# A change to a kernel

A Trainium2 kernel in raw Bass. Each change is traced through the code before it is run; then its result is given, and at the end why.

## The inputs

From the reference program:

~~~python
D_MODEL = 1024
BATCH = 1
SEQ = 512
DEPTH = 1
CONV_WIDTH = 512
CONV_KERNEL = 31
N_HEADS = 8
HEAD_K = 64
HEAD_V = 64
KEY_DIM = N_HEADS * HEAD_K
VAL_DIM = N_HEADS * HEAD_V
SHORT_CONV = 4
CHUNK = 64
N_GROUPS = 4
EXPERTS_PER_GROUP = 8
N_EXPERTS = N_GROUPS * EXPERTS_PER_GROUP
TOP_K = 2
D_EXPERT = 256
EPS = 1e-6
IN_SPLITS = (2 * CONV_WIDTH, KEY_DIM, KEY_DIM, VAL_DIM, VAL_DIM, N_HEADS, N_HEADS, D_MODEL, D_MODEL)
D_IN = 2 * CONV_WIDTH + 2 * KEY_DIM + 2 * VAL_DIM + 2 * N_HEADS + 2 * D_MODEL
kernel_name = 'hybrid_conformer_gdn_hiermoe'
_drawn_inputs = setup_inputs
def setup_inputs(seed: int = 0) -> dict:
    key = jax.random.key(seed)
    ks = jax.random.split(key, 24)
    L = DEPTH
    def nrm(k, shape, scale):
        return jax.random.normal(k, shape, dtype=jnp.float32) * scale
    def gain(k, shape):
        return 1.0 + 0.01 * jax.random.normal(k, shape, dtype=jnp.float32)
    dt = jnp.exp(jax.random.uniform(ks[12], (L, N_HEADS), minval=np.log(1e-3), maxval=np.log(1e-1)))
    return {
        'x': nrm(ks[0], (BATCH, SEQ, D_MODEL), 1.0),
        'norm_mix_gain': gain(ks[1], (L, D_MODEL)),
        'w_in': nrm(ks[2], (L, D_MODEL, D_IN), D_MODEL ** -0.5),
        'conv_dw_w': nrm(ks[3], (L, CONV_KERNEL, CONV_WIDTH), CONV_KERNEL ** -0.5),
        'conv_dw_b': nrm(ks[4], (L, CONV_WIDTH), 0.01),
        'conv_ln_gain': gain(ks[5], (L, CONV_WIDTH)),
        'conv_ln_bias': nrm(ks[6], (L, CONV_WIDTH), 0.01),
        'w_conv_out': nrm(ks[7], (L, CONV_WIDTH, D_MODEL), CONV_WIDTH ** -0.5),
        'gdn_conv_w': nrm(ks[8], (L, SHORT_CONV, 2 * KEY_DIM + VAL_DIM), SHORT_CONV ** -0.5),
        'gdn_a_log': jnp.log(jax.random.uniform(ks[9], (L, N_HEADS), minval=1.0, maxval=16.0)),
        'gdn_dt_bias': jnp.log(jnp.expm1(dt)),
        'gdn_norm_gain': gain(ks[10], (L, HEAD_V)),
        'w_gdn_out': nrm(ks[11], (L, VAL_DIM, D_MODEL), VAL_DIM ** -0.5),
        'w_out': nrm(ks[13], (L, D_MODEL, D_MODEL), D_MODEL ** -0.5),
        'norm_ffn_gain': gain(ks[14], (L, D_MODEL)),
        'w_router_group': nrm(ks[15], (L, D_MODEL, N_GROUPS), D_MODEL ** -0.5),
        'b_router_group': nrm(ks[16], (L, N_GROUPS), 0.01),
        'w_router_expert': nrm(ks[17], (L, D_MODEL, N_EXPERTS), D_MODEL ** -0.5),
        'b_router_expert': nrm(ks[18], (L, N_EXPERTS), 0.01),
        'w_expert_gate': nrm(ks[19], (L, N_EXPERTS, D_MODEL, D_EXPERT), D_MODEL ** -0.5),
        'w_expert_up': nrm(ks[20], (L, N_EXPERTS, D_MODEL, D_EXPERT), D_MODEL ** -0.5),
        'w_expert_down': nrm(ks[21], (L, N_EXPERTS, D_EXPERT, D_MODEL), D_EXPERT ** -0.5),
        'final_norm_gain': gain(ks[22], (D_MODEL,)),
    }
def setup_inputs(seed=0):
    import zlib
    import numpy as np
    out = dict(_drawn_inputs(seed))
    spreads = {}
    factors = {'norm_mix_gain': 3.958,
     'conv_dw_b': 3.702,
     'conv_ln_gain': 5.928,
     'conv_ln_bias': 6.505,
     'gdn_norm_gain': 3.866,
     'norm_ffn_gain': 3.301,
     'b_router_group': 5.264,
     'b_router_expert': 3.43,
     'final_norm_gain': 5.655}
    for name, (base, spread) in spreads.items():
        noise = np.random.default_rng([zlib.crc32(name.encode()), seed]).standard_normal(out[name].shape)
        drawn = base * np.exp(spread * noise) if base else spread * noise
        out[name] = __import__('jax').numpy.asarray(drawn.astype(out[name].dtype))
    for name, factor in factors.items():
        out[name] = (out[name] * factor).astype(out[name].dtype)
    return out
~~~

## The kernel

This version passes the check below. Parts that the changes do not touch are left out, as marked.

~~~python
from contextlib import ExitStack
import concourse.bass as bass
from concourse import mybir
F32 = mybir.dt.float32
FR = mybir.dt.float32r
I32 = mybir.dt.int32
ACT = mybir.ActivationFunctionType
ALU = mybir.AluOpType
AX = mybir.AxisListType
P = 128
EPS = 1e-6
NEG = -1e30
# ... lines 13 to 19 left out
    def tell(self, ins, name, by=1):
        ins.then_inc(self[name], by)
        self.count[name] = self.count.get(name, 0) + by
        return self.count[name]
def hybrid_layer(nc, a, out, h2_rows, y_rows, h2T_keep, CAP):
    _, T, D = a["x"].shape
    KT = D // P
    NT = T // P
    CW = a["w_conv_out"].shape[1]
    TAPS = a["conv_dw_w"].shape[1]
# ... lines 30 to 32 left out
    DK = VD // H
    NP = H // 2
    ST = a["gdn_conv_w"].shape[1]
    NG = a["w_router_group"].shape[2]
    NE = a["w_router_expert"].shape[2]
# ... lines 38 to 40 left out
    HALF = 512
    NH2 = D // HALF
    WSLOT = KT * HALF
# ... lines 44 to 59 left out
    NR = NG + NE
# ... lines 61 to 66 left out
    with ExitStack() as ctx:
        S = Signals(nc, ctx)
        tell = S.tell
        def wait(eng, name, n):
            if not isinstance(n, int) or n > 0:
                eng.wait_ge(S[name], n)
# ... lines 73 to 91 left out
        R_HT = take(KT * T)
        R_RING = take(3 * WSLOT)
# ... lines 94 to 102 left out
        R_UP = take(CF * (T + TAPS - 1))
        R_ACC = take(CF * T)
        R_TMP = take(4 * T)
        def parts(name, off, *shape, dt=FR):
# ... lines 107 to 109 left out
            with ExitStack() as below:
                if off > 0:
                    below.enter_context(nc.sbuf_tensor(f"{name}_below", [P, off], F32))
# ... lines 113 to 137 left out
        R_ONE = R_E0 + JE * CAP
        ones_r, triu_r = parts("ones_r", R_ONE, P), parts("triu_r", R_ONE + P, P)
# ... lines 140 to 143 left out
        x1 = at(R_HT, NT, D)
# ... lines 145 to 176 left out
        ident = at(take(P), P)
        triu = at(take(P), P)
        triu_s = at(take(P), P)
        tril_s = at(take(P), P)
        ones = at(take(P), P)
# ... lines 182 to 192 left out
        g1 = at(take(KT), KT)
# ... lines 194 to 203 left out
        epsb = at(take(1), 1)
# ... lines 205 to 208 left out
        sm = {n: at(take(NT), NT) for n in ("ss1", "r1", "ss2", "r2", "ss3", "r3", "gm", "gs", "gp", "m1", "m2", "w1",
                                            "w2", "tt", "p1", "p2", "s1", "s2", "v1", "v2", "ix", "mx")}
# ... lines 211 to 213 left out
        wg, wu = ([w[:, i, :, :] for w in wgu] for i in range(2))
        wd = [at(o + 2 * EPART, JE, D) for o in slot_at]
        assert slot_at[-1] + ESLOT <= R_ZG and EPART == JE * D
        R_Y = R_ZG
        ysb = [at(R_Y + i * D, D) for i in range(2)]
# ... lines 219 to 224 stand in the diff
        wr_wide = [at(R_S2 + 2 * D + k * NR, NL) for k in range(KT)]
        o2 = R_S2 + 2 * D + KT * NR + NL - NR
        assert o2 + D <= R_RING + 3 * WSLOT
        R_HE = (R_UP + 3 * D, R_MASK)
# ... lines 229 to 233 left out
        h2T = at(R_RING + WSLOT, KT, T)
        h2T_all = at(slot_at[5], KT, T)
        h2 = at(R_UP, NT, D)
        rt = R_TMP
        NRT = NT * NE
        def rte(i):
            return at(rt + i * NRT, NT, NE)
        lg = at(rt + 10 * NRT, NT, NR)
# ... lines 242 to 245 left out
        R_SORT = R_Y + 2 * NT * CAP + 4 * NRT
        tie_row, key_row, above, perm, on_diag, wide_row = (at(R_SORT + i * NE, NE) for i in range(6))
        rank_of = key_row
        tie_col, e_col, half_col, key_col, rank = (at(R_SORT + 6 * NE + i, 1) for i in range(5))
# ... lines 250 to 255 left out
        ohg = at(rt + 10 * NRT + NT * NR, NT, NG)
        dg = at(rt + 10 * NRT + NT * NR + NT * NG, NT, NG)
        rbias = at(rt + 10 * NRT + NT * NR + 2 * NT * NG, NR)
        descg = at(rt + 10 * NRT + NT * NR + 2 * NT * NG + NR, NT, NG)
        ovf = at(rt + 10 * NRT + NT * NR + 3 * NT * NG + NR, 2)
        e0 = rt + 10 * NRT + NT * NR + 3 * NT * NG + NR + 2
# ... lines 262 to 269 left out
        KH = KT // 2
# ... lines 271 to 275 left out
        bank = [ctx.enter_context(nc.psum_tensor(f"bank{i}", [P, 512], F32))[:, :] for i in range(8)]
# ... lines 277 to 309 left out
        def bc(ap, shape):
            return ap.to_broadcast(shape)
# ... lines 312 to 315 left out
        jobs = {}
# ... lines 317 to 359 left out
        def _(pe):
            used = [None] * 8
            order = list(range(8))
            held = []
            def begin(name, freed_by, b=None):
                if b is None:
                    b = next(i for i in order if i not in held)
                order.remove(b)
                order.append(b)
                if used[b] is not None:
                    wait(pe, *used[b])
                used[b] = freed_by
                jobs[name] = [b, None, None]
                return bank[b]
            def end(ins, name, fam):
                n = tell(ins, fam)
                jobs[name][1:] = [fam, n]
# ... lines 377 to 646 left out
            def scan_gate():
                half, m = halves.pop(0)
# ... lines 649 to 655 left out
            for c in range(NT):
# ... lines 657 to 676 left out
                end(ins, ("VN", c), "scan_mm")
                scan_gate()
                wait(pe, "vn_ready", c + 1)
                if c < NT - 1:
                    b = begin(("DS", c), ("S_ready", 2 * c + 2))
# ... lines 682 to 685 left out
                    end(ins, ("DS", c), "scan_mm")
                b = begin(("OV", c), ("ov_read", c + 1))
# ... lines 688 to 691 left out
                end(ins, ("OV", c), "OV_mm")
# ... lines 693 to 699 left out
            for m in range(KT):
                b = begin(("yc", m), ("yc_ready", m + 1))
# ... lines 702 to 705 left out
                end(ins, ("yc", m), "yc_mm")
# ... lines 707 to 710 left out
            wait(pe, "o_ready", NT + 1)
            for m in range(KT):
                b = begin(("yd", m), ("yc_ready", KT + m + 1))
                wait(pe, "b_lo", KT + m + 1)
                for f in range(NP):
# ... lines 716 to 748 stand in the diff
                    for m in range(KT):
                        if c == 0:
                            wait(pe, "w_lo_v", NPC + 4 * p + m // 2 + 1)
                        if c == 0 and p == 0:
                            wait(pe, "br_lo", CF + m + 1)
# ... lines 754 to 767 stand in the diff
            hot = Mx_r.rearrange("p c n -> p (c n)")
            pe.matmul(b[:, 0:NT * NE], triu_r, hot, start=True, stop=False)
            for d in range(1, NT):
                ins = pe.matmul(b[:, d * NE:NT * NE], ones_r, hot[:, 0:(NT - d) * NE], start=False, stop=(d == NT - 1))
            end(ins, "rank", "route_mm")
            b = begin("count", ("keys", 1), 5)
            for c in range(NT):
                pe.matmul(b[:, 0:NE], ones, Mx_r[:, c, :].bitcast(F32), start=(c == 0), stop=(c == NT - 1))
            for c in range(NT):
                ins = pe.matmul(b[0:NE, NE:NE + 1], Mx_r[:, c, :].bitcast(F32), ones[:, 0:1], start=(c == 0), stop=(c == NT - 1))
            end(ins, "count", "route_mm")
            b = begin("rows", ("perm_ready", 3), 4)
            for i in range(2 * NT):
                if i % NT == 0:
                    wait(pe, "M_onehot", 3 + i // NT)
# ... lines 783 to 785 left out
            end(ins, "rows", "route_mm")
            b = begin("order", ("sorted", 2), 5)
            wait(pe, "perm_ready", 2)
            pe.matmul(b[0:1, 0:NE], e_col[0:NE, :], perm[0:NE, :], start=True, stop=True)
            ins = pe.matmul(b[:, NE:2 * NE], ones[0:NE, :], on_diag[0:NE, :], start=True, stop=True)
            end(ins, "order", "route_mm")
            b = begin("rows_e", ("perm_ready", 5), 6)
            wait(pe, "perm_ready", 3)
            for q in range(2):
                ins = pe.transpose(b[0:NE, q * CAP:(q + 1) * CAP], rows_r[0:CAP, q, :], ident[0:CAP, 0:CAP])
            end(ins, "rows_e", "route_mm")
            b = begin("sorted", ("sorted", 8), 7)
# ... lines 798 to 807 left out
            end(ins, "sorted", "route_mm")
# ... lines 809 to 892 left out
            with pe.If(fv > 0):
# ... lines 894 to 899 left out
                wait(pe, "h2T_ready", 2 * NT - 1 + KT)
                with pe.Fori(0, NE) as e:
# ... lines 902 to 909 left out
                    for c in range(NT):
                        for hf in range(NH2):
                            if c == 0 and hf == 0:
                                pe.wait_ge(S["ov_hid"], e * JE + JE + 1)
                            pe.wait_ge(S["ov_acc"], e * 2 * NT + c * NH2 + hf + 1)
# ... lines 915 to 919 left out
        def ready(eng, name):
            b, fam, n = jobs[name]
            wait(eng, fam, n)
            return bank[b]
        @block.sync
        def _(sp):
# ... lines 926 to 928 left out
            sp.dma_start(g1, a["norm_mix_gain"][0].rearrange("(p k) -> p k", k=KT)).then_inc(S["ld_small"], 16)
# ... lines 930 to 974 left out
            wait(sp, *jobs[("VN", NT - 1)][1:])
# ... lines 976 to 981 left out
            for c in range(NT):
                sp.dma_start(x1[:, c, :], xv[c]).then_inc(S[f"ld_x{c}"], 16)
# ... lines 984 to 992 left out
                sp.dma_start(wd[j], wde[e]).then_inc(S[f"ld_d{j}"], 16)
            fixed = {e: HOME.index(e) for e in range(NFIX)}
            expert_dn(fixed[2], 2)
            expert_gu(fixed[3], 3, (0,))
# ... lines 997 to 1004 stand in the diff
            expert_dn(fixed[3], 3)
            expert_gu(fixed[5], 5, (1,))
            expert_dn(fixed[5], 5)
            for c in range(NT - 1):
                wait(sp, "h2_ready", c + 1)
                sp.dma_start(h2_rows[c * P:(c + 1) * P, :], h2[:, c, :]).then_inc(S["st_h2"], 16)
            wait(sp, "wo_mm", 2 * NT)
            expert_gu(fixed[5], 5, (0,))
            expert_gu(fixed[2], 2)
            wait(sp, "h2_ready", NT + 1)
            sp.dma_start(h2_rows[(NT - 1) * P:NT * P, :], h2[:, NT - 1, :]).then_inc(S["st_h2"], 16)
            expert_gu(fixed[0], 0)
            expert_gu(fixed[4], 4)
            expert_dn(fixed[4], 4)
            wait(sp, *jobs["logits"][1:])
            expert_dn(fixed[0], 0)
            wait(sp, "ld_h0", 16)
            expert_gu(fixed[1], 1)
            expert_dn(fixed[1], 1)
            wait(sp, "sorted", 1)
            for s in steps[NFIX:]:
                o = 0 if s == EXTRA else col_of[s]
# ... lines 1027 to 1033 left out
            sp.dma_start(gain3, a["final_norm_gain"].partition_broadcast(P)).then_inc(S["ld_part2"], 16)
# ... lines 1035 to 1051 left out
            for c in range(NT):
                wait(sp, "out_ready", c + 1)
                sp.dma_start(ov[c], x1[:, c, :]).then_inc(S["st_out"], 16)
            wait(sp, "st_out", 16 * NT)
        @block.gpsimd
        def _(gp):
            n_chain = [0]
            def link(ins):
                n_chain[0] += 1
                ins.then_inc(S["pool_chain"], 1)
                gp.wait_ge(S["pool_chain"], n_chain[0])
# ... lines 1063 to 1069 left out
            sel(ident, ones, [[1, P]], 0, -1, ALU.is_equal).then_inc(S["consts"], 1)
            sel(triu, ones, [[1, P]], 0, -1).then_inc(S["consts"], 1)
            sel(triu_s, ones, [[1, P]], -1, -1).then_inc(S["consts"], 1)
            sel(tril_s, ones, [[-1, P]], -1, 1).then_inc(S["consts"], 1)
# ... lines 1074 to 1147 left out
            gp.dma_start(rbias[:, 0:NG], a["b_router_group"][0].partition_broadcast(P)).then_inc(S["ld_rbias"], 16)
            gp.dma_start(rbias[:, NG:NR], a["b_router_expert"][0].partition_broadcast(P)).then_inc(S["ld_rbias"], 16)
            gp.memset(at(o2 - (NL - NR), NL - NR), 0.0).then_inc(S["rconst"], 1)
            gp.iota(desc, [[0, NT], [-1, NE]], NE, 0, allow_small_or_imprecise_dtypes=True).then_inc(S["rconst"], 1)
            gp.iota(descg, [[0, NT], [-1, NG]], NG, 0, allow_small_or_imprecise_dtypes=True).then_inc(S["rconst"], 1)
            gp.iota(rank_row, [[1, CAP]], 0, 0, allow_small_or_imprecise_dtypes=True).then_inc(S["rconst"], 1)
            gp.iota(code_c[:, 0, :, :], [[0, 2], [P, NT]], 1, 1, allow_small_or_imprecise_dtypes=True)\
                .then_inc(S["rconst"], 1)
            gp.iota(code_c[:, 1, :, :], [[T, 2], [P, NT]], 1, 1, allow_small_or_imprecise_dtypes=True)\
                .then_inc(S["rconst"], 1)
# ... lines 1158 to 1160 left out
            sel(half_col, half_col, [[0, 1]], -HP, 1, fill=-2.0).then_inc(S["rconst"], 1)
            gp.iota(e_col, [[0, 1]], 0, 1, allow_small_or_imprecise_dtypes=True).then_inc(S["rconst"], 1)
            link(gp.iota(tie_row, [[-1, NE]], NE - 1, 0, allow_small_or_imprecise_dtypes=True))
            gp.iota(tie_row[:, 0:NFIX], [[-1, NFIX]], first, 0, allow_small_or_imprecise_dtypes=True)\
                .then_inc(S["rconst"], 1)
# ... lines 1166 to 1169 left out
            gp.tensor_tensor(tie_col, tie_col, rank, ALU.add).then_inc(S["rconst"], 1)
# ... lines 1171 to 1210 left out
        def _(act):
            def copy(dst, src, fam, **kw):
                return tell(act.activation(dst, src, ACT.Copy, **kw), fam)
            for c in range(NT):
                act.wait_ge(S[f"ld_x{c}"], 16)
                act.activation(at(R_QK + c * D, D), xs[:, c, :], ACT.Square,
                               accum_out=sm["ss1"][:, c:c + 1]).then_inc(S["ss"], 1)
                act.wait_ge(S["ss"], c + 1)
                if c == 0:
                    act.wait_ge(S["eps_ready"], 1)
                act.activation(sm["ss1"][:, c:c + 1], sm["ss1"][:, c:c + 1], ACT.Sqrt, scale=1.0 / D,
                               bias=epsb).then_inc(S["norms"], 1)
# ... lines 1223 to 1225 left out
            def hi_part(s):
                wait(act, *arrived[s // NPC])
                if slot_user(s) is not None:
                    wait(act, *jobs[("w", slot_user(s))])
                act.activation(as_raw(w_hi[pslot(s)], s), raw(s), ACT.Copy).then_inc(S["w_hi"], 1)
            act.wait_ge(S["ld_small"], 96)
            act.activation(ab_hi, wab, ACT.Copy).then_inc(S["h_hi"], 1)
# ... lines 1233 to 1235 left out
            def softplus():
# ... lines 1237 to 1241 left out
                act.activation(sp_a, sp_a, ACT.Exp, scale=-1.0).then_inc(S["sp"], 1)
                act.wait_ge(S["sp"], 3)
                act.activation(sp_a, sp_a, ACT.Ln, bias=1.0).then_inc(S["sp"], 1)
# ... lines 1245 to 1249 left out
            def squares(n):
# ... lines 1251 to 1253 left out
                act.activation(sq[n % 2], (kT, qT)[n // NP][:, n % NP, :], ACT.Square).then_inc(S["sq_ready"], 1)
            def head_norms(n):
                act.wait_ge(S["ss_mm"], NP * n + NP)
                src = bank[jobs["ss"][0]][:, n * SC:(n + 1) * SC]
                dst, scale, bias = ((nk, 1.0, epsb), (nq, float(DK), epsb64))[n]
# ... lines 1259 to 1299 left out
            def gbc(h):
                if h >= GRP:
                    wait(act, "G_mm", h - GRP + 1)
                for c in range(NT):
                    act.activation(gb[h % GRP][:, c, :], tril_s, ACT.Copy, scale=gt[:, c, h:h + 1]).then_inc(S["gb_ready"], 1)
# ... lines 1305 to 1390 left out
            def square(i):
# ... lines 1392 to 1394 left out
                act.activation(lsq[i % 2], acc[:, i, :], ACT.Square).then_inc(S["lsq_ready"], 1)
# ... lines 1396 to 1426 left out
            def branch_hi(i):
# ... lines 1428 to 1430 left out
                act.activation(b_hi[i % 2], branch_raw(i), ACT.Copy).then_inc(S["b_hi"], 1)
            for c in range(NT):
                gate_c(2 * c)
                if c == NT - 1:
                    wait(act, *jobs[("KS", NT - 1)][1:])
# ... lines 1436 to 1440 left out
                act.activation(o_s, o_t, ACT.Square).then_inc(S["osq"], 1)
                act.wait_ge(S["oss"], c + 1)
                act.activation(ors[:, c, :], oss[:, c, :], ACT.Sqrt, scale=1.0 / DK, bias=epsb).then_inc(S["osq"], 1)
                if c < 2:
                    for i in (2 * c, 2 * c + 1):
                        act.wait_ge(S["xc_ready"], CF + i + 1)
                        o = i * (TAPS + 3)
                        act.activation(acc[:, i, :], acc[:, i, :], ACT.Silu, scale=par[:, o + TAPS + 1:o + TAPS + 2],
                                       bias=par[:, o + TAPS + 2:o + TAPS + 3]).then_inc(S["u_ready"], 1)
                        act.wait_ge(S["u_ready"], i + 1)
                        act.activation(u_hi[:, i, :], acc[:, i, :], ACT.Copy).then_inc(S["br_hi"], 1)
                gate_c(2 * c + 1)
            def wo_high(hf, q):
                wait(act, *arrived[cidx[f"wo{hf}"]])
                ks = slice(2 * q, 2 * q + 2)
                act.activation(wo_hi[hf][q // 2][:, 2 * (q % 2):2 * (q % 2) + 2, :],
                               at(place[cidx[f"wo{hf}"]], KT, HALF)[:, ks, :], ACT.Copy).then_inc(S["w_hi"], 1)
            def y_high(m):
                act.wait_ge(S["y_ready"], m + 1)
                act.activation(y_hi[2 * m // KT][:, m % (KT // 2), :], yT[:, m, :], ACT.Copy).then_inc(S["br_hi"], 1)
# ... lines 1461 to 1463 left out
            act.activation(o_hi.rearrange("p f (c n) -> p f c n", c=NT), oT, ACT.Copy).then_inc(S["br_hi"], 1)
# ... lines 1465 to 1481 left out
            y_high(KT - 1)
            wait(act, "yd_mm", KT)
            for q in range(4):
                wo_high(0, q)
# ... lines 1486 to 1507 stand in the diff
            act.activation(sm["tt"], sm["tt"], ACT.Exp).then_inc(S["route_exp"], 1)
            def heT_copy(g):
                wait(act, "ex_tr", g + 2 if g > 0 else 1)
                if g in ring_of and ring_of[g] >= 2:
# ... lines 1512 to 1514 left out
                for half in range(2):
                    if g == 0 and half == 1:
                        ins.then_inc(S["heT"], 1)
                        wait(act, "ex_tr", 2)
                    ins = act.activation(dst[:, half * KH:(half + 1) * KH, :],
                                         bank[half][:, 0:KH * n].rearrange("p (k n) -> p k n", k=KH), ACT.Copy)
                ins.then_inc(S["heT"], 1)
            def ex_silu(i):
                wait(act, "ex_gu", i + 1)
                wait(act, "ex_hid", i)
                o, n = bank[2 + i % 2], rows_of(steps[i])
# ... lines 1526 to 1530 left out
            def hidT_copy(i):
# ... lines 1532 to 1535 left out
                act.activation(dst, bank[4][:, 0:JE * rows_of(s)].rearrange("p (m n) -> p m n", m=JE), ACT.Copy)\
                    .then_inc(S["hidT"], 1)
            def ex_y(i):
                wait(act, f"st_y{i % 2}", 16 * (i // 2))
                n = rows_of(steps[i])
                if steps[i] in BROAD:
                    for hf in range(NH2):
                        wait(act, "ex_d", outs(i - 1) + hf + 1)
                        act.activation(ysb[i % 2][0:n, hf * HALF:(hf + 1) * HALF], bank[6 + hf][0:n, :], ACT.Copy)\
                            .then_inc(S["ex_y"], 1)
                else:
                    wait(act, "ex_d", outs(i))
                    act.activation(ysb[i % 2][:, 0:HALF], bank[6 + i % 2][:], ACT.Copy).then_inc(S["ex_y"], 1)
# ... lines 1549 to 1551 left out
            for i, s in enumerate(steps):
# ... lines 1553 to 1562 left out
            with act.If(fv > 0):
                for k in range(KT):
                    act.wait_ge(S["h2T_again"], k + 1)
                    act.activation(h2T_all[:, k, :], bank[k][:], ACT.Copy).then_inc(S["h2T_ready"], 1)
                with act.Fori(0, NE) as e:
                    for m in range(JE):
                        act.wait_ge(S["ex_gu"], 2 * (e * JE + m) + NSTEP + 1)
                        act.wait_ge(S["ov_hid"], e * JE + m + 1)
                        act.activation(osil, bank[0][:], ACT.Silu).then_inc(S["ex_sil"], 1)
# ... lines 1572 to 1580 stand in the diff
        def _(v):
            n_chain = [0]
            def link(ins):
                n_chain[0] += 1
                ins.then_inc(S["dve_chain"], 1)
                v.wait_ge(S["dve_chain"], n_chain[0])
            TT, TS, STT = v.tensor_tensor, v.tensor_scalar, v.scalar_tensor_tensor
            link(v.memset(epsb, EPS))
            v.memset(epsb64, EPS * DK).then_inc(S["eps_ready"], 1)
            for c in range(NT):
                v.wait_ge(S["norms"], c + 1)
                link(v.reciprocal(sm["r1"][:, c:c + 1], sm["ss1"][:, c:c + 1]))
                TS(xs[:, c, :], xs[:, c, :], sm["r1"][:, c:c + 1], None, ALU.mult).then_inc(S["xs_ready"], 1)
            v.wait_ge(S["ld_small"], 96)
            for k in range(KT):
                src = ready(v, ("hT", k))
                v.wait_ge(S["h_hi"], k + 1)
                tell(STT(out=h_lo[:, k, :], in0=src[:], scalar=g1[:, k:k + 1], in1=h_hi[:, k, :].bitcast(F32),
# ... lines 1599 to 1609 left out
            def dw(n):
                for _ in range(n):
# ... lines 1612 to 1615 left out
                    prev = bank[dw_bank[i % 2]][:]
                    into = prev if t < TAPS - 1 else acc[:, i, :]
                    if t == 0:
                        if i >= 2:
                            v.wait_ge(S["dw_done"], i - 1)
                        ins = TS(into, upad[:, i, 0:T], par[:, o:o + 1], par[:, o + TAPS:o + TAPS + 1], ALU.mult,
# ... lines 1622 to 1668 left out
            TT(gt, sp_b, bc(alog.unsqueeze(1), [P, NT, H]), ALU.mult).then_inc(S["y_sp"], 1)
# ... lines 1670 to 1699 left out
            def decayed(h):
                kk = ready(v, ("KK", h))
# ... lines 1702 to 1793 left out
            for c in range(NT):
# ... lines 1795 to 1835 left out
                v.tensor_reduce(oss[:, c, :], heads(o_s), AX.X, ALU.add).then_inc(S["oss"], 1)
                if c > 0:
                    gated(c - 1)
            def wo_low(hf, q):
                v.wait_ge(S["w_hi"], LAST_PIECE + 1 + 4 * (1 - hf) + q + 1)
                ks = slice(2 * q, 2 * q + 2)
                half = slice(2 * (q % 2), 2 * (q % 2) + 2)
                TT(wo_lo[hf][q // 2][:, half, :], at(place[cidx[f"wo{hf}"]], KT, HALF)[:, ks, :],
                   wo_hi[hf][q // 2][:, half, :].bitcast(F32), ALU.subtract)\
# ... lines 1845 to 1863 left out
            for m_ in range(KT):
                src = ready(v, ("yd", m_))
                tell(TT(sig[1][:, m_, :], sig[1][:, m_, :], src[:], ALU.mult), "yc_ready")
                v.wait_ge(S["yc_ready"], KT + m_ + 1)
                TT(yT[:, m_, :], yT[:, m_, :], sig[1][:, m_, :], ALU.add).then_inc(S["y_ready"], 1)
                if m_ > 0:
                    y_low(m_ - 1)
# ... lines 1871 to 1877 stand in the diff
                xx = x1[:, c, hf * HALF:(hf + 1) * HALF]
                tell(TT(xx, xx, src[:], ALU.add), "x1_ready")
# ... lines 1880 to 1903 stand in the diff
            def first_max(dst, x, n, dsc, mx):
                link(v.tensor_reduce(sm[mx], x, AX.X, ALU.max))
                link(TT(dst, x, col(mx, n), ALU.is_equal))
                link(TT(dst, dst, dsc, ALU.mult))
                link(v.tensor_reduce(sm["ix"], dst, AX.X, ALU.max))
                link(TT(dst, dst, col("ix", n), ALU.is_equal))
            glog, elog = lg[:, :, 0:NG], lg[:, :, NG:NR]
            first_max(ohg, glog, NG, descg, "gm")
            TT(dg, glog, col("gm", NG), ALU.subtract).then_inc(S["route_dif"], 1)
            link(TS(ohg, ohg, -NEG, NEG, ALU.mult, ALU.add))
            link(TT(le.rearrange("p c (g e) -> p c g e", g=NG), elog.rearrange("p c (g e) -> p c g e", g=NG),
                    bc(ohg.unsqueeze(3), [P, NT, NG, EG]), ALU.add))
            first_max(oh1, le, NE, desc, "m1")
            link(STT(out=rtmp, in0=oh1, scalar=4 * NEG, in1=le, op0=ALU.mult, op1=ALU.add))
            first_max(oh2, rtmp, NE, desc, "m2")
            TT(Mx_r, oh1, oh2, ALU.add).then_inc(S["M_onehot"], 1)
            for r, oh in enumerate((oh1, oh2)):
                for q in range(2):
                    TT(codes[:, r, :, q, :], oh, bc(code_c[:, q, r, :].unsqueeze(2), [P, NT, NE]), ALU.mult)\
                        .then_inc(S["codes"], 1)
            TT(sm["tt"], sm["m2"], sm["m1"], ALU.subtract).then_inc(S["route_dif"], 1)
            v.wait_ge(S["route_exp"], 1)
            link(v.tensor_reduce(sm["gs"], dg, AX.X, ALU.add))
            v.wait_ge(S["route_exp"], 2)
            link(TS(sm["gp"], sm["tt"], 1.0, None, ALU.add))
            link(TT(sm["gp"], sm["gp"], sm["gs"], ALU.mult))
            link(v.reciprocal(sm["w1"], sm["gp"]))
            link(TT(sm["w2"], sm["w1"], sm["tt"], ALU.mult))
            src = ready(v, "rank")
            tell(v.tensor_copy(pos.rearrange("p a b -> p (a b)"), src[:, 0:NT * NE]), "routed")
            v.wait_ge(S["routed"], 2)
            v.wait_ge(S["M_onehot"], 2)
            v.wait_ge(S["codes"], 4)
            for r, oh in enumerate((oh1, oh2)):
                tmp, pr = (rtmp, rtmp2)[r], f"p{r + 1}"
                link(TT(tmp, oh, pos, ALU.mult))
                link(v.tensor_reduce(sm[pr], tmp, AX.X, ALU.add))
                for c in range(NT):
                    ins = TS(row_of[:, r, c, :], rank_row, sm[pr][:, c:c + 1], None, ALU.is_equal)
                    if c == NT - 1:
                        ins.then_inc(S["M_onehot"], 1)
# ... lines 1945 to 1953 stand in the diff
            link(v.tensor_reduce(rank[0:NE, :], above[0:NE, :], AX.X, ALU.add))
            TS(perm[0:NE, :], rank_row[0:NE, 0:NE], rank[0:NE, :], None, ALU.is_equal).then_inc(S["perm_ready"], 1)
            TS(on_diag[0:NE, :], ident[0:NE, 0:NE], rank[0:NE, :], None, ALU.mult).then_inc(S["perm_ready"], 1)
            def row_index(codes_of, tmp):
                link(TS(tmp, codes_of, 0.0, NO_ROW, ALU.is_equal, ALU.mult))
                link(STT(out=tmp, in0=codes_of, scalar=-1.0, in1=tmp, op0=ALU.add, op1=ALU.add))
            def half_index(codes_of, tmp):
                link(TS(tmp, codes_of, 0.0, NO_ROW, ALU.is_equal, ALU.mult))
                link(STT(out=tmp, in0=codes_of, scalar=2.0, in1=tmp, op0=ALU.mult, op1=ALU.add))
# ... lines 1963 to 1974 left out
            v.tensor_copy(both_e[0:NE], bc(o[:, :, 0:NARROW].unsqueeze(2), [NE, 2, 2, NARROW])).then_inc(S["perm_ready"], 1)
# ... lines 1976 to 1980 left out
            link(TS(tmp, tmp, half_col, None, ALU.add))
# ... lines 1982 to 1992 left out
            for i, members in enumerate((low, high)):
# ... lines 1994 to 2000 left out
            TS(wide_row, rank_of, float(NW), rest, ALU.is_lt, ALU.mult).then_inc(S["sorted"], 1)
# ... lines 2002 to 2014 left out
            for r, (oh, w) in enumerate(((oh1, "w1"), (oh2, "w2"))):
# ... lines 2016 to 2021 left out
                else:
                    link(TT(rtmp, oh, col("ix", NE), ALU.mult))
                    link(TT(cov, cov, rtmp, ALU.add))
            link(TT(sm["mx"], sm["v1"], sm["v2"], ALU.add))
            link(TS(sm["mx"], sm["mx"], -1.0, 2.0, ALU.mult, ALU.add))
            v.tensor_reduce(ovf[:, 0:1], sm["mx"], AX.X, ALU.add).then_inc(S["route_dif"], 1)
            for i, s in enumerate(steps):
                wait(v, "ex_sil", i + 1)
                wait(v, "ex_ht", i)
                o, n = bank[2 + i % 2], rows_of(s)
# ... lines 2032 to 2040 left out
            with v.If(fv > 0):
# ... lines 2042 to 2047 left out
                with v.Fori(0, NE) as e:
                    for m in range(JE):
                        v.wait_ge(S["ex_gu"], 2 * (e * JE + m) + NSTEP + 2)
                        v.wait_ge(S["ex_sil"], e * JE + m + NSTEP + 1)
                        TT(ohid[:, m, :], osil, bank[1][:], ALU.mult).then_inc(S["ov_hid"], 1)
                    for c in range(NT):
                        for hf in range(NH2):
                            v.wait_ge(S["ex_d"], e * 2 * NT + c * NH2 + hf + outs(NSTEP - 1) + 1)
                            xx = x1[:, c, hf * HALF:(hf + 1) * HALF]
                            ins = STT(out=xx, in0=bank[2][:], scalar=cov[:, c, 0:1], in1=xx, op0=ALU.mult, op1=ALU.add)
                            ins.then_inc(S["ov_acc"], 1)
                    v.tensor_copy(rtmp[:, :, 0:NE - 1], cov[:, :, 1:NE]).then_inc(S["ov_shift"], 1)
                    v.wait_ge(S["ov_shift"], e * 2 + 2)
                    v.tensor_copy(cov[:, :, 0:NE - 1], rtmp[:, :, 0:NE - 1]).then_inc(S["ov_shift"], 1)
# ... lines 2062 to 2068 stand in the diff
                STT(out=x1[:, c, :], in0=x1[:, c, :], scalar=sm["gm"][:, c:c + 1], in1=gain3, op0=ALU.mult,
                    op1=ALU.mult).then_inc(S["out_ready"], 1)
            for c in range(NT):
                v.wait_ge(S[f"ld_x{c}"], 48)
                for r in range(2):
                    ins = STT(out=x1[:, c, :], in0=gath[c][:, r, :], scalar=sm[f"w{r + 1}"][:, c:c + 1], in1=x1[:, c, :],
                              op0=ALU.mult, op1=ALU.add)
# ... lines 2076 to 2082 left out
_INS = ['x', 'norm_mix_gain', 'w_in', 'conv_dw_w', 'conv_dw_b', 'conv_ln_gain', 'conv_ln_bias', 'w_conv_out',
        'gdn_conv_w', 'gdn_a_log', 'gdn_dt_bias', 'gdn_norm_gain', 'w_gdn_out', 'w_out', 'norm_ffn_gain',
        'w_router_group', 'b_router_group', 'w_router_expert', 'b_router_expert', 'w_expert_gate', 'w_expert_up',
# ... lines 2086 to 2105 left out
~~~

## The check

Each version is built for the chip and then run in the instruction-level simulator with its race detector on. The run must end, and the outputs must be finite and agree with the reference within bounds. A version can fail by a data race, a semaphore race, a deadlock, NaN or inf, wrong values, a read of memory that it has not written, or a refusal by the build. The simulator fills memory that was never written with NaN and refuses most reads of bytes that still belong to an earlier tile.

## Change 1, to the kernel above

~~~diff
--- before.py
+++ after.py
@@ -219,6 +219,7 @@
         R_S2 = R_RING + 2 * WSLOT
         assert R_Y + 2 * D <= R_UP
         gain2 = at(R_S2, D)
+        gcol = g1
         gain3 = at(slot_at[HOME[3]], D)
         wr = at(R_S2 + 2 * D, KT, NR)
         NL = 64
@@ -716,33 +717,31 @@
                     ins = split_product(b[:], (b_hi[m % 2][:, f, :], b_lo[m % 2][:, f, :]),
                                         (o_hi[:, f, :], o_lo[:, :, f, :]), f == 0, f == NP - 1)
                 end(ins, ("yd", m), "yd_mm")
-            def normed(c):
-                return "h2_ready", c + 1 + (c == NT - 1)
             def copied(c, half):
-                if (c, half) == (NT - 2, 0):
-                    return "h2_ready", NT
-                return "h2T_ready", 2 * c + half + (c < NT - 2)
-            def h2_tile(c):
-                for half in range(2):
-                    b = begin(("h2T", c, half), copied(c, half))
-                    wait(pe, *normed(c))
-                    for k in range(4):
-                        ins = pe.transpose(b[:, k * P:(k + 1) * P],
-                                           h2[:, c, :].rearrange("p (q k) -> p k q", k=KT)[:, 4 * half + k, :], ident)
-                    end(ins, ("h2T", c, half), "route_mm")
-            def logits_tile(c):
-                if c == 0:
+                if half == 1:
+                    return "h2T_ready", c + 1
+                return ("h2T_ready", NT + c + 1) if c < NT - 1 else ("h2_ready", NT)
+            def turn(c, half):
+                b = begin(("xT", c, half), copied(c, half))
+                wait(pe, "x1_ready", (1 - half) * NT + c + 1)
+                for k in range(KH):
+                    kk = half * KH + k
+                    ins = pe.transpose(b[:, k * P:(k + 1) * P], x1[:, c, kk * P:(kk + 1) * P], ident)
+                end(ins, ("xT", c, half), "route_mm")
+            def logits_half(c, half):
+                if c == 0 and half == 1:
                     begin("logits", ("routed", 1))
                     held.append(jobs["logits"][0])
-                    wait(pe, "ld_part2", 48)
+                    wait(pe, "wr_ready", 1)
                     wait(pe, "rconst", 1)
                 b = bank[jobs["logits"][0]]
-                for k in range(KT):
-                    if k % KH == 0:
-                        wait(pe, *copied(c, k // KH))
+                wait(pe, *copied(c, half))
+                for k in range(half * KH, half * KH + KH):
                     ins = pe.matmul(b[:, c * NL:(c + 1) * NL], h2T[:, k, c * P:(c + 1) * P], wr_wide[k],
-                                    start=(k == 0), stop=(k == KT - 1))
-                end(ins, "logits", "route_mm")
+                                    start=(k == KH), stop=(k == KH - 1))
+                if half == 0:
+                    end(ins, "logits", "route_mm")
+                    jobs["logits", c] = list(jobs["logits"])
             for p, hf in enumerate((1, 0)):
                 for c in range(NT):
                     b = begin(("wo", c, hf), ("x1_ready", p * NT + c + 1))
@@ -754,14 +753,15 @@
                         i, k = divmod(m, KT // 2)
                         ins = split_product(b[:], [y[i][:, k, c * P:(c + 1) * P] for y in (y_hi, y_lo)],
                                             [w[hf][i][:, k, :] for w in (wo_hi, wo_lo)], m == 0, m == KT - 1)
+                        if m == 2 and (p, c) != (0, 0):
+                            turn((c - 1) % NT, 1 if p == 0 or c == 0 else 0)
+                        if m == 6 and p == 1 and c > 0:
+                            logits_half(c - 1, 1)
+                            logits_half(c - 1, 0)
                     end(ins, ("wo", c, hf), "wo_mm")
-                    if p == 1 and c > 0:
-                        h2_tile(c - 1)
-                    if p == 1 and c > 1:
-                        logits_tile(c - 2)
-            logits_tile(NT - 2)
-            h2_tile(NT - 1)
-            logits_tile(NT - 1)
+            logits_half(NT - 1, 1)
+            turn(NT - 1, 0)
+            logits_half(NT - 1, 0)
             held.clear()
             b = begin("rank", ("routed", 2))
             wait(pe, "M_onehot", 2)
@@ -997,8 +997,9 @@
             wait(sp, "b_lo", KT)
             load(cidx["wo0"])
             sp.dma_start(gain2, a["norm_ffn_gain"][0].partition_broadcast(P)).then_inc(S["ld_part2"], 16)
-            sp.dma_start(wr[:, :, 0:NG], a["w_router_group"][0].rearrange("(p k) n -> p k n", k=KT)).then_inc(S["ld_part2"], 16)
-            sp.dma_start(wr[:, :, NG:NR], a["w_router_expert"][0].rearrange("(p k) n -> p k n", k=KT)).then_inc(S["ld_part2"], 16)
+            sp.dma_start(wr[:, :, 0:NG], a["w_router_group"][0].rearrange("(k p) n -> p k n", p=P)).then_inc(S["ld_part2"], 16)
+            sp.dma_start(wr[:, :, NG:NR], a["w_router_expert"][0].rearrange("(k p) n -> p k n", p=P)).then_inc(S["ld_part2"], 16)
+            sp.dma_start(gcol, a["norm_ffn_gain"][0].rearrange("(k p) -> p k", p=P), allow_slow_non_contiguous=True).then_inc(S["ld_part2"], 16)
             wait(sp, "yd_mm", KT)
             expert_gu(fixed[3], 3, (1,))
             wait(sp, "wo_mm", NT)
@@ -1486,22 +1487,26 @@
             junk = at(o2, D)
             act.wait_ge(S["yc_mm"], KT)
             act.wait_ge(S["yc_ready"], 2 * KT)
-            def h2T_copy(c):
-                for half in range(1 if c == NT - 2 else 0, 2):
-                    tell(act.activation(h2T[:, 4 * half:4 * half + 4, c * P:(c + 1) * P],
-                                        ready(act, ("h2T", c, half)).rearrange("p (k n) -> p k n", k=4), ACT.Copy),
-                         "h2T_ready")
-            for c in range(NT):
-                act.wait_ge(S["x1_ready"], NT + c + 1)
-                if c > 0:
-                    act.wait_ge(S["ss"], NT + c)
-                act.activation(junk, x1[:, c, :], ACT.Square, accum_out=sm["ss2"][:, c:c + 1]).then_inc(S["ss"], 1)
-                act.wait_ge(S["ss"], NT + c + 1)
-                act.activation(sm["ss2"][:, c:c + 1], sm["ss2"][:, c:c + 1], ACT.Sqrt, scale=1.0 / D,
-                               bias=epsb).then_inc(S["rms"], 1)
-                if c > 0:
-                    h2T_copy(c - 1)
-            h2T_copy(NT - 1)
+            def xT_copy(c, half):
+                tell(act.activation(h2T[:, KH * half:KH * half + KH, c * P:(c + 1) * P],
+                                    ready(act, ("xT", c, half)).rearrange("p (k n) -> p k n", k=KH), ACT.Copy),
+                     "h2T_ready")
+            for p, (hf, part) in enumerate(((1, "s1"), (0, "ss2"))):
+                for c in range(NT):
+                    act.wait_ge(S["x1_ready"], p * NT + c + 1)
+                    if p + c > 0:
+                        act.wait_ge(S["ss"], (p + 1) * NT + c)
+                    act.activation(junk[:, 0:HALF], x1[:, c, hf * HALF:(hf + 1) * HALF], ACT.Square,
+                                   accum_out=sm[part][:, c:c + 1]).then_inc(S["ss"], 1)
+                    if p == 1:
+                        act.wait_ge(S["ss"], 2 * NT + c + 1)
+                        if c == 0:
+                            act.wait_ge(S["x1_ready"], NT + 1)
+                            act.wait_ge(S["half_ss"], 1)
+                        act.activation(sm["ss2"][:, c:c + 1], sm["ss2"][:, c:c + 1], ACT.Sqrt, scale=1.0 / D,
+                                       bias=sm["s2"][:, c:c + 1]).then_inc(S["rms"], 1)
+                    if (p, c) != (1, NT - 1):
+                        xT_copy(c, hf)
             act.wait_ge(S["route_dif"], 1)
             act.activation(dg, dg, ACT.Exp).then_inc(S["route_exp"], 1)
             act.wait_ge(S["route_dif"], 2)
@@ -1572,9 +1577,9 @@
             for c in range(NT):
                 act.wait_ge(S["x2_ready"], c + 1)
                 if c > 0:
-                    act.wait_ge(S["ss"], 2 * NT + c)
+                    act.wait_ge(S["ss"], 3 * NT + c)
                 act.activation(at(R_UP, D), x1[:, c, :], ACT.Square, accum_out=sm["ss3"][:, c:c + 1]).then_inc(S["ss"], 1)
-                act.wait_ge(S["ss"], 2 * NT + c + 1)
+                act.wait_ge(S["ss"], 3 * NT + c + 1)
                 act.activation(sm["r3"][:, c:c + 1], sm["ss3"][:, c:c + 1], ACT.Sqrt, scale=1.0 / D,
                                bias=epsb).then_inc(S["rms"], 1)
         @block.vector
@@ -1871,7 +1876,8 @@
             y_low(KT - 1)
             for q in range(4):
                 wo_low(0, q)
-            v.wait_ge(S["ld_part2"], 48)
+            v.wait_ge(S["ld_part2"], 64)
+            TT(wr, wr, bc(gcol.unsqueeze(2), [P, KT, NR]), ALU.mult).then_inc(S["wr_ready"], 1)
             v.wait_ge(S["yc_mm"], KT)
             def add_half(c, hf):
                 src = ready(v, ("wo", c, hf))
@@ -1880,24 +1886,31 @@
             for c in range(NT):
                 v.wait_ge(S[f"ld_x{c}"], 32)
                 add_half(c, 1)
+            v.wait_ge(S["ss"], 2 * NT)
+            TS(sm["s2"], sm["s1"], 1.0 / D, EPS, ALU.mult, ALU.add).then_inc(S["half_ss"], 1)
+            v.tensor_copy(ones_r, ones)
+            v.tensor_copy(triu_r, triu_s).then_inc(S["M_onehot"], 1)
+            v.wait_ge(S["ld_rbias"], 32)
+            v.wait_ge(S["rconst"], 10)
+            def logits_of(c):
+                b, fam, n = jobs["logits", c]
+                wait(v, fam, n)
+                return STT(out=lg[:, c, :], in0=bank[b][:, c * NL:c * NL + NR], scalar=sm["r2"][:, c:c + 1], in1=rbias,
+                           op0=ALU.mult, op1=ALU.add)
             for c in range(NT):
+                if c > 0:
+                    logits_of(c - 1)
                 add_half(c, 0)
                 if c == NT - 1:
-                    src = ready(v, ("h2T", NT - 2, 0))
-                    v.tensor_copy(h2T[:, 0:KH, (NT - 2) * P:(NT - 1) * P], src.rearrange("p (k n) -> p k n", k=KH))\
+                    src = ready(v, ("xT", c, 0))
+                    v.tensor_copy(h2T[:, 0:KH, c * P:(c + 1) * P], src.rearrange("p (k n) -> p k n", k=KH))\
                         .then_inc(S["h2_ready"], 1)
                 v.wait_ge(S["rms"], c + 1)
                 link(v.reciprocal(sm["r2"][:, c:c + 1], sm["ss2"][:, c:c + 1]))
                 v.wait_ge(S["x1_ready"], NT + c + 1)
                 STT(out=h2[:, c, :], in0=x1[:, c, :], scalar=sm["r2"][:, c:c + 1], in1=gain2, op0=ALU.mult,
                     op1=ALU.mult).then_inc(S["h2_ready"], 1)
-            v.tensor_copy(ones_r, ones)
-            v.tensor_copy(triu_r, triu_s).then_inc(S["M_onehot"], 1)
-            v.wait_ge(S["ld_rbias"], 32)
-            v.wait_ge(S["rconst"], 10)
-            src = ready(v, "logits")
-            tell(TT(lg, src[:, 0:NT * NL].rearrange("p (c n) -> p c n", c=NT)[:, :, 0:NR], bc(rbias.unsqueeze(1), [P, NT, NR]),
-                    ALU.add), "routed")
+            tell(logits_of(NT - 1), "routed")
             v.wait_ge(S["routed"], 1)
             def col(s, n):
                 return bc(sm[s].unsqueeze(2), [P, NT, n])
@@ -1945,9 +1958,9 @@
                     else:
                         link(ins)
             src = ready(v, "count")
-            link(STT(out=key_row[0:NE, :], in0=src[0:NE, 0:NE], scalar=float(NE), in1=tie_row[0:NE, :], op0=ALU.mult,
+            link(STT(out=key_row[0:NE, :], in0=src[0:NE, 0:NE], scalar=-float(NE), in1=tie_row[0:NE, :], op0=ALU.mult,
                      op1=ALU.add))
-            STT(out=key_col[0:NE, :], in0=src[0:NE, NE:NE + 1], scalar=float(NE), in1=tie_col[0:NE, :], op0=ALU.mult,
+            STT(out=key_col[0:NE, :], in0=src[0:NE, NE:NE + 1], scalar=-float(NE), in1=tie_col[0:NE, :], op0=ALU.mult,
                 op1=ALU.add).then_inc(S["keys"], 1)
             v.wait_ge(S["keys"], 1)
             link(TS(above[0:NE, :], key_row[0:NE, :], key_col[0:NE, :], None, ALU.is_gt))
@@ -2062,7 +2075,7 @@
                     v.wait_ge(S["ov_shift"], e * 2 + 3)
                 v.wait_ge(S["ov_acc"], 2 * NT * NE + 1)
             v.engine_nop().then_inc(S["ov_over"], 1)
-            v.wait_ge(S["ld_part2"], 64)
+            v.wait_ge(S["ld_part2"], 80)
             def final(c):
                 v.wait_ge(S["rms"], NT + c + 1)
                 link(v.reciprocal(sm["gm"][:, c:c + 1], sm["r3"][:, c:c + 1]))
~~~

### Trace

1. The hunks in order.
- `gcol = g1`: a second name for the [P, KT] gain tile.
- PE: `h2_tile` and `logits_tile` become `turn` and `logits_half`. They touch x1, h2T, the held logits bank, and `x1_ready`, `h2T_ready`, `h2_ready`, `wr_ready`, `route_mm`.
- SP: the router weights load as `(k p)`. A fourth load into gcol takes `ld_part2` to 64.
- ACT: squares run per half into s1 and ss2. `xT_copy` fills h2T, and `ss` grows by NT.
- ACT tail: the ss3 thresholds move to 3*NT.
- DVE: wr is scaled, s2 is formed, ones_r and triu_r are written earlier, and logits are read per tile.
- DVE: the count factor in the sort keys becomes `-float(NE)`; the final `ld_part2` wait is 80.

2. Does the layout agree? `x1[:, c, kk*P:(kk+1)*P]` transposed puts feature kk*128+p on partition p. wr and gcol both use `(k p)`, so h2T[:, k] meets wr[:, k]. The product is x1·(g·w). `logits_of` multiplies by r2 and adds rbias, which is algebraically the old normalised logit. Values agree.

3. Who writes g1 before the scale, and who still reads it? The gcol DMA follows `wait(sp, "b_lo", KT)`, and the printed DVE read of g1 is in the h_lo loop, far earlier on that queue. DVE waits 64 = 4*16, the full sum of four loads, before `TT(wr, ...)`. PE waits `wr_ready` 1. The last window, wr_wide[7], runs 28 columns past wr into the memset zeros, covered by `rconst` 1. gain3 makes 80. Closed.

4. The `ss` counts with NT=4. Four come from the opening. In p=0, c=0..3 raise it to 5..8; in p=1 it reaches 9..12. The wait before each square is (p+1)*4+c, namely 5, 6, 7 and then 8 at p=1,c=0, so junk is reused in order. DVE reads s1 after `ss` 8. ss3 waits 12+c and 13+c. Sqrt gets ss2/D + (s1/D + EPS), with s2 covered by `half_ss`. A [P,1] bias operand is legal.

5. The h2T signals. ACT copies (0..3, half 1) give `h2T_ready` 1..4 and (0..2, half 0) give 5..7. `copied(c,1)` is c+1 and `copied(c,0)` is 5+c. DVE copies (3,0) after three h2 increments, so `h2_ready` becomes 4 = NT, and the last h2 makes NT+1 for SP. The total of 7 keeps the overflow wait `2 * NT - 1 + KT` true.

6. Can the queues lock? At p=0,c=1,m=2 PE turns (0,1) on `x1_ready` 1. At p=0,c=3 it turns (2,1). At p=1,c=0 it turns (3,1) on `x1_ready` 4. DVE's `ss` 8 needs ACT's fourth square, which needs the copy of (2,1), already turned. At p=1,c=1, turn (0,0) needs `x1_ready` 5. ACT then squares, takes `half_ss`, and copies, giving 5. PE at m=6 runs logits 0, and DVE's `logits_of(0)` proceeds. At the last trip, turn (3,0) needs `x1_ready` 8, which follows `logits_of(2)`, fed at wo(3,0), m=6. No cycle appears. The gpsimd waits ahead of `rconst` 10 are left out.

7. Do turns and logits disturb the open wo accumulation? `begin` moves the wo bank to the end of `order`, so each nested begin takes another bank, and the logits bank is held. In that bank, start is at k=4 and stop at k=3, running 4..7 then 0..3. No other start falls between. The next tile's start clears has_written bits, not data, as the Trainium skill's PSUM page states, so finished columns survive. Seventeen begins before and after keep the rotation length.

8. Is the logits bank read while PE writes it? For a middle trip, PE writes tile 1 at wo(2,0), m=6. Its turn(1,0) at m=2 waited `x1_ready` 6, which DVE raises after `logits_of(0)`. Ordered. Tile 2 is ordered the same way by `x1_ready` 7.

9. The tail differs. `logits_half(NT - 1, 1)` stands before `turn(NT - 1, 0)`, and its only wait is `h2T_ready` 4, met long before. DVE's `logits_of(2)` may still be reading the same bank. The read covers columns 128..163 and the write 192..255, so no byte is shared. The skill's PSUM page still makes simultaneous access by two engines to one bank and quadrant a collision, disjoint columns included. The exposure is real.

10. How close in time are they? After tile 2's `route_mm` increment, PE must run the m=7 split product, several matmuls 512 columns wide, before tile 3 starts. DVE needs only a 36-column read, though its h2(2) of 1024 elements comes first. That h2 starts at `rms` 3. From the same point ACT does a 512-column copy, then PE eight logits matmuls, then m=7. DVE should finish first. `head_norms(n)` in the passing code reads column slices of one `ss` bank as parts complete, but the PE lines for that are left out. The tail is the main risk, not a certain collision.

11. The moved `ones_r` and `triu_r` writes now come while PE reads y and wo tiles. R_ONE derives from R_E0, whose definition is left out. PE still waits `M_onehot` 2 before rank. No printed overlap exists.

12. Does negating the count break routing? Keys become tie - 32*count, still distinct integers within each class, and row and column use the same sign, so `rank` stays a permutation. Light experts then take the wide ranks and heavy ones the narrow ranks. Rows left out go into `cov`, and the `If(fv > 0)` pass adds them over all experts with `cov` as scalar. The printed structure makes this a speed loss, not a value change. The lines computing `first` and v1, v2 are left out. The overflow `Fori` counts on `ex_gu`, `ov_acc` and `ov_hid` are untouched.

13. Late readers: `lg` is read after `routed` 1, raised by the last `logits_of`. SP's wait on jobs["logits"] takes the final count, since `end` overwrites that entry at each tile; `jobs["logits", c]` is a list copy, so it keeps the count of tile c.

14. Weighing: no certain failure appears on the printed lines. The riskiest access is the tail write of logits tile 3 beside the read of tile 2. It is separated by disjoint columns and by the m=7 product, not by a semaphore. Second is the reversed sort, which leans on the overflow pass. The forecast is a narrow pass, with a bank conflict as the likeliest failure.

Verdict before the run: it passes the check (chance of passing: 54 in 100).

### Result

The version failed with a data race.

~~~text
PsumBankConflict: PSUM bank conflict (core 0): DVE READ(bank7) and the earlier PE WRITE(bank7) both use PSUM bank 7, partitions 0-31, and nothing orders them: the earlier instruction is PE instruction #2144 and engine DVE is only synchronized with PE instructions through #2137.
Prior Instruction I-2706 :  PE Matmult out=[dt.float32@bank7_set+192:[[512, 128], [1, 64]]] in=[dt.float32@arena_set+14588:[[52800, 128], [1, 64]], dt.float32@arena_set+12160:[[52800, 128], [1, 128]]] start_tensor_calc=False stop_tensor_calc=False tile_size=(128, 128) tile_position=(0, 0) 
Current Instruction I-7340 : DVE TensorScalarPtr wait:S[route_mm]>=10 out=[dt.float32@arena_set+48576:[[52800, 128], [1, 36]]] in=[dt.float32@bank7_set+128:[[512, 128], [1, 36]], dt.float32@arena_set+52483:[[52800, 128], [1, 1]], dt.float32@arena_set+48680:[[52800, 128], [1, 36]]] op0=AluOpType.mult reverse0=False op1=AluOpType.add reverse1=False apply_transpose=False is_tensor_scalar_addr=False is_scalar_tensor_tensor=True is_tensor_tensor_scan=False negate_second_output=False 
~~~

## Trying a fix

Step 9 found this: PE #2144 is `logits_half(NT - 1, 1)` at bank7+192, and the DVE read at bank7+128, after `route_mm` 10, is `logits_of(2)`. PE's write must wait until that read ends; `x1_ready` 8 inside `turn(NT - 1, 0)` already proves it.

~~~diff
--- before.py
+++ after.py
@@ -760,6 +760,6 @@
                             logits_half(c - 1, 0)
                     end(ins, ("wo", c, hf), "wo_mm")
+            turn(NT - 1, 0)
             logits_half(NT - 1, 1)
-            turn(NT - 1, 0)
             logits_half(NT - 1, 0)
             held.clear()
~~~

DVE raises `x1_ready` 8 in `add_half(3, 0)`, after `logits_of(2)`, so both halves of tile 3 now follow the read, as in the middle trips. The moved half begins no bank and raises no semaphore, so `route_mm` stays 11 for the turn and 12 for the logits; no wait cycle forms. The remaining risk is the negated count in the sort keys, whose effect the bank conflict may have hidden and which leans on left-out lines. Chance of passing: 77 in 100.

The patched version passed the check.

The run confirms that turning tile 3 first orders its logits write after the read of tile 2, and that the counts still close; it was not run on a chip. The patch cures the fault. It gives up the overlap of four tile 3 products with the wait for `x1_ready` 8, which also covers `add_half(3, 0)`. The printed middle trips need no mending. The negated count passed here but was not tested alone.

## Why change 1 failed

The rule is that a PE write and a DVE read of one PSUM bank and quadrant must be ordered by a semaphore, even for disjoint columns. The message applies it, and the Trainium skill's PSUM page agrees. Before the change, DVE read the logits once, after the last tile's product, and the bank's reuse waited for `routed` 1, so no logits write could meet a read.

A chip is exposed too: where a matmul write and a VectorE read overlap in time in one bank and quadrant, the PSUM page gives `PSUM_COLLISION`, and colliding reads mostly return wrong data. Whether these two would meet was not run.

The trace in hindsight. Step 9 found the exact pair and the collision rule. Step 10 then discarded it: "DVE should finish first". It assumed that estimated durations can stand in for a semaphore, but an estimate proves no order either way. Its count was off too: it put all eight logits matmuls of tile 2 after ACT's copy, but only the four of half 0 wait for that copy; half 1 waits for `h2T_ready` 3. Comparing the tail with step 8 settles it: the middle trips write a tile only after a turn whose `x1_ready` wait follows the previous read, and the tail had that turn one line too late.

Step 10 also leaned on `head_norms`, whose PE side is not printed; another bank's use orders nothing here. Step 14 forecast "a narrow pass", though the order is missing on every schedule.

Step 8 is right: tiles 1 and 2 are protected by `x1_ready` 6 and 7. Step 12 expected no value failure from the negated count, and the patched version passed with it; that it costs only speed was not measured and stays unproved.

To carry over. When one late read of a shared PSUM bank is split into a read per tile, check for each next tile's write, the last included, that the writer first waits for a signal raised after the previous tile's read; disjoint columns and estimated durations do not order the pair.
